# A change to a kernel

A Trainium2 kernel in Tile. Each change is traced through the code before it is run; then its result is given, and at the end why.

## The inputs

From the reference program:

~~~python
D_MODEL = 2048
BATCH = 1
SEQ = 256
DEPTH = 1
N_MIXERS = 2
HEAD_DIM = 128
GDN_QK_HEADS = D_MODEL // HEAD_DIM
GDN_V_HEADS = 2 * GDN_QK_HEADS
GDN_CONV = 4
GDN_CHUNK = 64
GDN_DQK = GDN_QK_HEADS * HEAD_DIM
GDN_DV = GDN_V_HEADS * HEAD_DIM
GDN_CONV_CH = 2 * GDN_DQK + GDN_DV
GDN_IN = GDN_CONV_CH + GDN_DV + 2 * GDN_V_HEADS
NSA_Q_HEADS = D_MODEL // HEAD_DIM
NSA_KV_HEADS = NSA_Q_HEADS // 4
NSA_GROUP = NSA_Q_HEADS // NSA_KV_HEADS
N_BRANCH = 3
CMP_LEN = 32
CMP_STRIDE = 16
SLC_LEN = 64
SLC_TOP = 16
WINDOW = 512
NSA_QBLOCK = 64
NSA_DQ = NSA_Q_HEADS * HEAD_DIM
NSA_DKV = NSA_KV_HEADS * HEAD_DIM
NSA_IN = NSA_DQ + 6 * NSA_DKV + NSA_Q_HEADS * N_BRANCH
_FF_RAW = -(-8 * D_MODEL // 3)
D_FF = -(-_FF_RAW // 256) * 256
ROPE_THETA = 10000.0
POS_OFFSET_MAX = 32768
LN_EPS = 1e-5
NORM_EPS = 1e-6
ALPHA_DN = (2 * DEPTH) ** 0.25
BETA_DN = (8 * DEPTH) ** -0.25
CHUNK = 64
CONV_WIDTH = D_MODEL
CONV_K = 3
SSM_WIDTH = D_MODEL // 2
SSM_GROUP = 16
SSM_STATE = 64
def setup_inputs(seed=0):
    out = dict(first_inputs(seed))
    for name, value in second_inputs(seed + 1).items():
        if name != "x":
            out[name + "_2"] = value
    return out
def setup_inputs(seed=0):
    import zlib
    import numpy as np
    out = dict(_drawn_inputs(seed))
    spreads = {}
    factors = {'mod_b': 4.884,
     'ln_b': 3.617,
     'gdn_norm_w': 3.353,
     'norm_g_2': 5.887,
     'a_re_2': 64.0,
     'a_im_2': 64.0,
     'log_dt_2': 64.0,
     'b_re_2': 64.0,
     'b_im_2': 64.0,
     'c_re_2': 64.0,
     'c_im_2': 64.0,
     'b_glu_2': 200.0,
     'final_g_2': 22.039,
     'd_skip_2': 4.817,
     'w_glu_2': 7.005,
     'w_out_b_2': 4.262}
    for name, (base, spread) in spreads.items():
        noise = np.random.default_rng([zlib.crc32(name.encode()), seed]).standard_normal(out[name].shape)
        drawn = base * np.exp(spread * noise) if base else spread * noise
        out[name] = __import__('jax').numpy.asarray(drawn.astype(out[name].dtype))
    for name, factor in factors.items():
        out[name] = (out[name] * factor).astype(out[name].dtype)
    return out
~~~

## The kernel

This version passes the check below. Parts that the changes do not touch are left out, as marked.

~~~python
import math
from contextlib import ExitStack
import numpy as np
import concourse.bass as bass
import concourse.tile as tile
from concourse import mybir
F32 = mybir.dt.float32
F32R = mybir.dt.float32r
I32 = mybir.dt.int32
AF = mybir.ActivationFunctionType
OP = mybir.AluOpType
T = 256
D = 2048
KD = D // 128
# ... lines 15 to 17 left out
HG = NV // NG
# ... lines 19 to 22 left out
LN_EPS = 1e-5
NORM_EPS = 1e-6
# ... lines 25 to 46 left out
FFN_KO = [("gu", f + h * KF) for f in range(KO // 2) for h in range(2)]
TWO_KO = [IN2["u"] + i for i in range(8)] + [IN2[n] + f for f in range(2) for n in ("v", "cg", "bg", "za")][:6]
def plan():
    units = []
    def add(blocks):
        for i in range(0, len(blocks), U):
            units.append(blocks[i:i + U])
    def outer(name, fts):
        for kt in range(KD):
            add([(name, kt, ft) for ft in fts])
    add([("gi", kt, ft) for kts in START_K for tiles in START for _, ft in tiles for kt in kts])
    add([("gi", kt, ft) for _, ft in REST for kt in range(KD)])
    for a in (0, 16):
        add([("go", kt, ft) for ft in range(KD) for kt in range(a, a + 16)])
    outer("gu", [ft for _, ft in FFN_KO])
    for g in range(2):
        f0 = KO // 2 if g == 0 else FG
        add([("gu", kt, f + h * KF) for f in range(f0, FG * (g + 1)) for h in range(2) for kt in range(KD)])
        add([("gd", kt, ft) for ft in range(KD) for kt in range(FG * g, FG * (g + 1))])
    outer("wi", TWO_KO)
    add([("wi", kt, IN2[n] + f) for f in range(1, 16) for n in ("v", "cg", "bg", "za")
         if IN2[n] + f not in TWO_KO for kt in range(KD)])
    add([b for f in range(8) for b in [("wg", kt, f) for kt in range(8)]
         + [("wi", kt, IN2["zb"] + f) for kt in range(KD)]])
    add([b for f in range(16) for b in [("wi", kt, IN2["ga"] + f) for kt in range(KD)]
         + [("wa", kt, f) for kt in range(16)] + [("wi", kt, IN2["gb"] + f) for kt in range(KD)]
         + [("wb", kt, f) for kt in range(8)]])
    add([("wo", kt, f) for f in range(16) for kt in range(16)])
    return units
def rsqrt(nc, pool, dst, src, n, name):
# ... lines 77 to 81 left out
    v.tensor_scalar(i, src.bitcast(I32), 1, None, op0=OP.logical_shift_right)
    v.tensor_scalar(y.bitcast(I32), i, -1.0, 1597463007.0, op0=OP.mult, op1=OP.add)
    v.tensor_scalar(h, src, -0.5, None, op0=OP.mult)
    for k in range(3):
        v.tensor_tensor(t, y, y, op=OP.mult)
        v.tensor_tensor(t, t, h, op=OP.mult)
        v.scalar_tensor_tensor(dst if k == 2 else y, t, 1.5, y, op0=OP.add, op1=OP.mult)
EXP_C = [1.0 / math.factorial(k) for k in range(9)]
def exp_exact(nc, pool, dst, src, like, name):
# ... lines 91 to 97 left out
    X, N, P, I = view(x), view(n), view(p), view(i)
    v.tensor_scalar(X, src, -87.0, 88.0, op0=OP.max, op1=OP.min)
# ... lines 100 to 108 left out
    v.tensor_scalar(I, I, 23, None, op0=OP.logical_shift_left)
    v.scalar_tensor_tensor(dst, P, 1.0, I.bitcast(F32), op0=OP.add, op1=OP.mult)
class Scratch:
    def __init__(self, tile_, first):
        self.t, self.i = tile_, first
    def tile(self, shape, dtype, name=None):
        v = self.t[:shape[0], self.i, :int(np.prod(shape[1:]))]
        self.i += 1
        return v if dtype == F32 else v.bitcast(dtype)
class Timed:
    def __init__(self, eng, name, K):
        self.eng, self.name, self.K = eng, name, K
    def __getattr__(self, fn):
        f = getattr(self.eng, fn)
        def call(*a, **k):
            f(*a, **k)
            return self.K.spent(self.name, fn, a, k)
        self.__dict__[fn] = call
        return call
class Engines:
    def __init__(self, nc, K):
# ... lines 130 to 137 stand in the diff
        self.nc = Engines(tc.nc, self)
        self.t = {n: 0.0 for n in ("tensor", "vector", "scalar", "gpsimd", "dma")}
        self.cur = None
        self.slots, self.slot_of, self.nslot = [0.0] * 5, {}, 0
        self.units = plan()
        self.off = np.cumsum([0] + [len(u) * 128 * 128 for u in self.units])
        pool = lambda **k: ctx.enter_context(tc.tile_pool(**k))
        self.const = pool(name="const", bufs=1)
        self.wpool = pool(name="wpool", bufs=1)
        self.big = pool(name="big", bufs=1)
        self.psum = pool(name="psum", bufs=1, space=bass.MemoryType.PSUM)
        self.dram = pool(name="dram", bufs=1, space=bass.MemoryType.DRAM)
        self.PF, self.RAW, self.WB = 8, 6, 5
        self.loaded = self.split_done = 0
        self.raw, self.hl = {}, {}
        self.u, self.b = -1, 0
        self.gens = []
        self.flags, self.released, self.there = {}, {}, {}
        self.m_open = []
        self.nfront = 0
        self.alive = {}
    def load_to(self, n):
        n = min(n, len(self.units))
        while self.loaded < n:
# ... lines 162 to 165 left out
            src = bass.AP(tensor=w.tensor, offset=w.offset + int(self.off[u]),
                          ap=[[nb * 128, 128], [1, nb * 128]])
            self.nc.sync.dma_start(r[:, :nb].rearrange("p b f -> p (b f)"), src)
            self.raw[u] = r
            self.loaded += 1
    def split_to(self, n):
        n = min(n, len(self.units))
        while self.split_done < n:
# ... lines 174 to 180 left out
            now, c = self.t["tensor"], nb * 128
            vec = max(now, self.t["vector"]) + 0.13 + c * 0.00105
            eng = self.nc.vector if vec <= max(now, self.t["gpsimd"]) + 0.12 + c * 0.0022 else self.nc.gpsimd
            eng.tensor_tensor(l[:, :nb], r[:, :nb], h[:, :nb].bitcast(F32), op=OP.subtract)
# ... lines 185 to 199 left out
    def mm3(self, ps, key, xh, xl, start, stop):
        h, l = self.block(key)
        t = self.nc.tensor
        t.matmul(ps, lhsT=h, rhs=xh, start=start, stop=False, skip_group_check=True)
        t.matmul(ps, lhsT=h, rhs=xl, start=False, stop=False, skip_group_check=True)
        t.matmul(ps, lhsT=l, rhs=xh, start=False, stop=stop, skip_group_check=True)
    def job(self, ps, name, ft, kts, xh, xl, clear=True):
        for i, kt in enumerate(kts):
            self.mm3(ps, (name, kt, ft), xh(kt), xl(kt), clear and i == 0, i == len(kts) - 1)
    def spent(self, name, fn, a, k):
        t = self.t
        out = a[0] if a else k.get("out")
        n = int(np.prod(out.shape[1:]))
        names = [x.tensor.name for x in a + tuple(k.values()) if hasattr(x, "tensor")]
        after = max([self.there.get(x, 0.0) for x in names[name == "tensor":]])
# ... lines 215 to 218 left out
        else:
            if name == "tensor":
                rhs = k.get("rhs", out)
# ... lines 222 to 230 left out
            t[name] = max(after, t[name]) + c
            end = t[name] + lat
            for x in names:
                if x in self.slot_of:
                    self.slots[self.slot_of[x]] = max(self.slots[self.slot_of[x]], end)
        self.there[out.tensor.name] = end
# ... lines 237 to 246 stand in the diff
        now = t["tensor"]
# ... lines 248 to 254 stand in the diff
                except StopIteration:
                    if self.gens.index(s) < self.nfront:
                        self.nfront -= 1
                    self.gens.remove(s)
                    break
                finally:
                    self.cur = None
                if c is None:
                    break
    def idle(self, done, what):
        n = 0
        while not done():
            t0, g0 = dict(self.t), len(self.gens)
            self.step()
            if self.t == t0 and len(self.gens) == g0:
                self.t["tensor"] += 0.3
            n += 1
            assert n < 20000, (what, [s.gen.__name__ for s in self.gens])
    def drain(self):
        self.idle(lambda: all(s.low for s in self.gens), "drain")
    def at(self, t):
        self.cur.ready = max(self.cur.ready, t)
    def ahead(self, dst, src, eng=None):
        r = self.cur.ready
        t = (eng or self.nc.sync).dma_start(dst, src)
        self.cur.ready = r
        return t
    def get(self, tag, n):
        while self.alive.get(tag, 0) >= n:
            yield None
        self.alive[tag] = self.alive.get(tag, 0) + 1
        rel = self.released.setdefault(tag, [0.0] * n)
        t = rel.pop(0)
        if self.cur and t > self.cur.ready:
            self.at(t)
            yield 1
    def put(self, tag, k=1):
        self.alive[tag] -= k
        self.released[tag] += [self.cur.ready if self.cur else self.t["tensor"]] * k
    def flag(self, key):
        self.flags[key] = self.cur.ready if self.cur else self.t["tensor"]
    def wait(self, *keys):
        while not all(k in self.flags for k in keys):
            yield None
        t = max([self.flags[k] for k in keys], default=0.0)
        if t > self.cur.ready:
            self.at(t)
            yield 1
    def need(self, *keys):
        self.idle(lambda: all(k in self.flags for k in keys), keys)
        self.t["tensor"] = max(self.t["tensor"], *[self.flags[k] for k in keys])
    def ps_m(self, shape=(128, 2, T), name="psm", readers=1):
# ... lines 307 to 309 left out
        self.m_open.append([readers])
# ... lines 311 to 314 left out
    def ps_s(self, shape=(128, 512), name="pss"):
        p = self.psum.tile(list(shape), F32, tag="s", name=name, bufs=5)
        self.slot_of = {n: i for n, i in self.slot_of.items() if i != self.nslot % 5}
        self.slot_of[p[:].tensor.name] = self.nslot % 5
        self.nslot += 1
        return p
# ... lines 321 to 323 left out
    def constants(self):
        nc, A, c = self.nc, self.A, self.const
        def get(name, shape, eng=None):
            t = c.tile(shape, F32, name="c_" + name)
            (eng or nc.scalar).dma_start(t[:], A[name])
            return t
        self.cvec = get("cvec", [128, KD])
        self.modb = get("modb", [128, 6, KD])
        self.ident = get("ident", [128, 128])
        self.mask = get("mask", [128, 128])
        nc.vector.tensor_scalar(self.mask[:], self.mask[:], 8192.0, -8192.0, op0=OP.mult, op1=OP.add)
        self.convw = get("convw", [128, 64, 4])
        self.small = get("small", [128, 1])
# ... lines 337 to 340 left out
        self.lng = get("lng", [128, 2, KD])
        self.lnb = get("lnb", [128, 2, KD])
        self.gains = get("gains", [128, 2, KD])
        self.convw2 = get("convw2", [128, 16, 3])
        self.s5d = get("s5d", [128, 8])
        self.bglu = get("bglu", [128, 8])
        nc.vector.tensor_scalar(self.bglu[:], self.bglu[:], 0.5, None, op0=OP.mult)
        self.s5r = c.tile([128, 32], F32, name="s5r")
        self.s5tab = self.dram.tile([8, 2, 128, 4, T], F32, name="s5tab")
        self.s5bt = self.dram.tile([2, 128, 8, 128], F32, name="s5bt")
        self.sums = c.tile([128, 4], F32, name="sums")
        self.ones = c.tile([128, 128], F32, name="ones")
        nc.vector.memset(self.ones[:], 1.0)
        self.cond = c.tile([128, KD], F32, name="cond")
        nc.scalar.activation(self.cond[:], self.cvec[:], AF.Silu)
        self.modv = c.tile([128, 6, KD], F32, name="modv")
        nc.vector.tensor_scalar(self.modb[:, 1], self.modb[:, 1], 1.0, None, op0=OP.add)
        nc.vector.tensor_scalar(self.modb[:, 2], self.modb[:, 2], 1.0, None, op0=OP.add)
        nc.vector.tensor_scalar(self.modb[:, 4], self.modb[:, 4], 1.0, None, op0=OP.add)
        nc.vector.tensor_scalar(self.modb[:, 5], self.modb[:, 5], 1.0, None, op0=OP.add)
    def modulate(self, sp):
# ... lines 362 to 364 left out
        def load(i):
            kt, q = divmod(i, 4)
            if kt < KD:
                m = sp.tile([128, 4, 256], F32, tag="mod", name="mod", bufs=9)
                mods[i] = m, self.ahead(m[:], self.A["moda"][kt, :, 4 * q:4 * q + 4])
                if q == 3:
                    xs[kt] = sp.tile([128, T], F32, tag="x", name="x", bufs=3)
                    self.ahead(xs[kt][:], self.A["xt"][:, kt])
# ... lines 373 to 375 left out
        for kt in range(KD):
            two = [sp.tile([128, 256], F32, tag="two", name="two", bufs=4) for _ in range(2)]
            acc = [sp.tile([128, 256], F32, tag="acc", name="acc", bufs=4) for _ in range(2)]
            for q in range(4):
                m, t = mods.pop(4 * kt + q)
                self.at(t)
                yield 1
                load(4 * kt + q + 6)
# ... lines 384 to 394 left out
            x = xs.pop(kt)
            g.tensor_tensor(two[0][:], two[0][:], acc[1][:], op=OP.add)
            yield 1
            ps = self.ps_s((128, 2, 128))
            for s in range(2):
                for i, a in enumerate((acc[0], two[0])):
                    nc.tensor.matmul(ps[:, s], lhsT=a[:, 128 * s:128 * s + 128], rhs=self.ones[:],
                                     start=i == 0, stop=i == 1, skip_group_check=True)
            mv = self.modv
            for s in (1, 0):
                v.tensor_tensor(mv[:, s, kt:kt + 1], ps[:, 1 - s, 0:1], self.modb[:, s, kt:kt + 1], op=OP.add)
            sc, sh = mv[:, 1, kt:kt + 1], mv[:, 0, kt:kt + 1]
            nc.scalar.activation(self.hk(kt), x[:], AF.Identity, bias=sh, scale=sc)
            hf = sp.tile([128, T], F32, tag="hf", name="hf", bufs=2)
            v.tensor_scalar(hf[:], x[:], sc, sh, op0=OP.mult, op1=OP.add)
            v.tensor_tensor(self.lk(kt), hf[:], self.hk(kt).bitcast(F32), op=OP.subtract)
            self.flag(("h", kt))
            yield 1
    def gather(self, tiles, dst, ps, ent, first, last):
        if first:
            self.nc.scalar.activation(dst, ps, AF.Copy)
        else:
            self.nc.vector.tensor_tensor(dst, ps, dst, op=OP.add)
        self.ps_done(ent)
        if last:
            for i, (kind, ft) in enumerate(tiles):
                self.front(self.consumer(kind, ft, dst[:, i], None))
            yield 1
    def gdn(self):
        nc, tc = self.nc, self.tc
        self.acts("x")
        hk, lk = self.hk, self.lk
# ... lines 427 to 435 left out
        for g in list(range(ZLEAD)) + [NG - 1]:
            self.hold("og", OGB)
            self.og[g] = self.ogp.tile([128, HG, T], F32, tag="og", name="og", bufs=OGB)
        for tiles in START:
            kind, ft = tiles[0]
            if kind == "ba":
                self.place.append(self.og[NG - 1][:, 0:1])
            elif kind == "z":
                g, i = divmod(ft - 64, HG)
                self.place.append(self.og[g][:, i:i + 2])
            else:
                i = ft % 16
                self.hold("qk", QKB)
                self.qk[i] = self.qkp.tile([128, 2, T], F32, tag="qk", name="qk", bufs=QKB)
                self.place.append(self.qk[i][:])
        start = tc.tile_pool(name="start", bufs=1)
        sp = start.__enter__()
        self.load_to(2)
        self.add(self.modulate(sp))
        for n, kts in enumerate(START_K):
            self.need(*[("h", kt) for kt in kts])
            if n == len(START_K) - 1:
                exp_exact(nc, sp, self.nal, self.nal, ([128, NV], lambda t: t[:]), "e2")
# ... lines 459 to 461 left out
                self.gp = gctx.enter_context(tc.tile_pool(name="gdn", bufs=1))
                self.add(self.gemv((2, 3, 4, 5)), low=True)
# ... lines 464 to 467 left out
                self.add(self.g_solve(), free=True)
            for tiles, dst in zip(START, self.place):
                ps = self.ps_m()
                for i, (kind, ft) in enumerate(tiles):
                    self.job(ps[:, i], "gi", ft, kts, hk, lk, i == 0)
                self.front(self.gather(tiles, dst, ps[:, :len(tiles)], self.m_open[-1], n == 0,
# ... lines 474 to 478 left out
    def hold(self, tag, n):
        for _ in self.get(tag, n):
# ... lines 481 to 509 left out
    def conv_v(self, ps, ent, ft):
# ... lines 511 to 516 left out
        yield from self.wait("gates")
# ... lines 518 to 533 left out
        while g not in self.og:
# ... lines 535 to 594 left out
    def g_decay(self, g):
        nc = self.nc
        yield from self.wait("rows", ("kq", g - 1) if g else "rows")
        E = self.gp.tile([128, HG, 2, 128], F32, tag="E", name="E")
        b = self.bgd
        src = bass.AP(tensor=b.tensor, offset=b[:].offset + HG * g * T, ap=[[0, 128], [1, HG * T]])
# ... lines 601 to 613 left out
    def g_kq(self, g):
# ... lines 615 to 617 left out
        yield from self.wait(*[(k, q0 + i) for k in "kq" for i in range(2)])
        yield from self.get("cols", 5)
        yield from self.get("sq", 1)
        sq = self.gp.tile([128, 2, 2, T], F32, tag="sq", name="sq")
# ... lines 622 to 635 left out
        yield from self.wait("gates")
        cl = self.gp.tile([128, 4, HG, 2], F32, tag="cl", name="cl", bufs=5)
        hs = slice(HG * g, HG * g + HG)
        for s in range(2):
            rk = r[:, s, 0, :, None].to_broadcast([128, 2, 2])
# ... lines 641 to 660 left out
        EB = self.gp.tile([128, HG, 2, 128], F32, tag="sq", name="EB")
# ... lines 662 to 664 left out
        yield from self.wait(("E", g))
# ... lines 666 to 702 left out
    def g_solve(self):
# ... lines 704 to 722 left out
        for g in range(NG):
# ... lines 724 to 728 left out
            yield from self.wait(("kq", g))
# ... lines 730 to 753 left out
    def relayout(self, g):
        yield from self.get("TT", 1)
        TT = self.gp.tile([128, 8, 64], F32, tag="TT", name="TT")
        for b in range(2):
            src = bass.AP(tensor=self.xd.tensor, offset=self.xd[:].offset + b * 4096,
# ... lines 759 to 763 left out
    def g_chain(self, g):
# ... lines 765 to 767 left out
        yield from self.wait(("solve", g), ("chain", g - 1) if g else ("solve", g), *[("v", h) for h in hs])
# ... lines 769 to 777 left out
        for s in range(2):
            rr = [self.bv[h][:, s] for h in hs]
# ... lines 780 to 831 left out
        sq = gp.tile([128, 2, HG, 128], F32, tag="sq", name="osq")
# ... lines 833 to 837 left out
        f = gp.tile([128, 2, HG], F32, tag="of", name="of")
# ... lines 839 to 852 left out
        yield from self.wait(*[("z", h) for h in hs])
        og = self.og[g]
        for i0 in range(0, HG, 2):
            p = self.ps_s((128, 2, T))
# ... lines 857 to 863 left out
        self.put("cols")
        self.flag(("chain", g))
    def gemv(self, vecs, chunk=256, kb=2):
# ... lines 867 to 869 left out
        jobs = [(vec, c, k) for vec in vecs for c in range(D // chunk) for k in range(0, KD, kb)]
        raws = {}
        def load(i):
            if i < len(jobs):
                vec, c, k = jobs[i]
                r = pool.tile([128, kb, chunk], F32, tag="mraw", name="mraw", bufs=4)
                w = slice(c * chunk, (c + 1) * chunk)
# ... lines 877 to 879 left out
        for i, (vec, c, k) in enumerate(jobs):
            load(i + 2)
            r, t = raws.pop(i)
            if k == 0:
                acc, acc2 = [pool.tile([128, chunk], F32, tag="macc", name="macc", bufs=2) for _ in range(2)]
# ... lines 885 to 897 left out
            p = self.ps_s((128, n, 128))
            for j in range(n):
                nc.tensor.matmul(p[:, j], lhsT=acc[:, j * 128:(j + 1) * 128], rhs=self.ones[:],
                                 start=True, stop=True)
            w = slice(n * c, n * c + n)
            v.tensor_tensor(self.modv[:, vec, w], p[:, :, 0], self.modb[:, vec, w], op=OP.add)
            if c == D // chunk - 1:
                self.flag(("mod", vec))
    def gdn_out(self):
# ... lines 907 to 909 left out
        self.need(("mod", 2))
        def split(g, h, l):
            nc.scalar.activation(h[:], self.og[g][:], AF.Copy)
            v.tensor_tensor(l[:], self.og[g][:], h[:].bitcast(F32), op=OP.subtract)
            self.put("og")
            del self.og[g]
        def evict(half, f, ps, ent):
            r = self.rk(f)
            v.scalar_tensor_tensor(r, ps, self.modv[:, 2, f:f + 1], r, op0=OP.mult, op1=OP.add)
            self.ps_done(ent)
            self.flag(("r", half, f))
# ... lines 921 to 923 left out
        def fetch(q):
            yield from self.get("og", OGB)
# ... lines 926 to 930 left out
            self.flag(("x", q))
            yield 1
        for half in range(2):
# ... lines 934 to 936 left out
            else:
                self.need(("chain", NG - 1))
# ... lines 939 to 943 left out
                self.front(self.centre(pp, 0, [("r", 1, f) for f in range(8)]))
            for g in range(4):
                self.need(("chain", 4 * half + g))
# ... lines 947 to 950 left out
            for f in range(KD):
# ... lines 952 to 954 left out
                if half == 0:
                    self.need(("x", f // 4))
                self.front(evict(half, f, ps[:, 0], self.m_open[-1]))
        self.need(("mod", 3), ("mod", 4))
# ... lines 959 to 963 left out
        self.hq, self.lq = [[self.big.tile([128, 4, T], F32R, tag="act%s%d" % (p, q), name=name + p)
                             for q in range(4)] for p in "hl"]
    def hk(self, k):
        return self.hq[k // 4][:, k % 4]
    def lk(self, k):
        return self.lq[k // 4][:, k % 4]
    def rk(self, k):
        return self.r[k // 4][:, k % 4]
    def centre(self, pool, which, keys):
        yield from self.wait(*keys)
        nc = self.nc
        nc.vector.memset(self.sums[:], 0.0)
        p = self.ps_s((128, T))
        for k in range(8):
            nc.tensor.matmul(p[:], lhsT=self.ones[:], rhs=self.rk(k), start=k == 0, stop=k == 7)
        self.mid = pool.tile([128, T], F32, tag="mid", name="mid")
        nc.scalar.activation(self.mid[:], p[:], AF.Copy, scale=2.0 / D)
        self.flag(("mid", which))
        yield 1
        for q, eng in enumerate((nc.vector, nc.gpsimd)):
            eng.tensor_tensor(self.r[q][:], self.r[q][:], self.bcast(self.mid, 4, T), op=OP.subtract)
        yield 1
        for k in range(8):
            yield from self.tile_sums(pool, which, k)
    def centred(self, pool, which, k):
        if k < 8:
            return
        yield from self.wait(("mid", which))
        self.nc.vector.tensor_tensor(self.rk(k), self.rk(k), self.mid[:], op=OP.subtract)
        yield from self.tile_sums(pool, which, k)
    def tile_sums(self, pool, which, k, mean=True):
        nc = self.nc
        yield from self.get("sqt", 2)
        sq = pool.tile([128, T], F32, tag="sqt", name="sqt", bufs=2)
        nc.scalar.activation(sq[:], self.rk(k), AF.Square)
        yield 1
        p = self.ps_s((128, 4))
        for i in range(0 if mean else 2, 4):
            src = (self.rk(k), sq[:])[i // 2]
            nc.tensor.matmul(p[:, i:i + 1], lhsT=src[:, i % 2 * 128:i % 2 * 128 + 128], rhs=self.ones[:, 0:1],
                             start=i == (0 if mean else 2), stop=i == 3, skip_group_check=True)
        self.put("sqt")
        w = slice(0 if mean else 2, 4)
# ... lines 1007 to 1018 stand in the diff
        if n == 4:
            v.tensor_scalar(c[:, 0:2], self.sums[:, 0:2], 1.0 / D, None, op0=OP.mult)
            v.tensor_tensor(r[:, 2:4], c[:, 0:2], c[:, 0:2], op=OP.mult)
            v.tensor_tensor(c[:, 2:4], c[:, 2:4], r[:, 2:4], op=OP.subtract)
# ... lines 1023 to 1052 stand in the diff
        nc, tc = self.nc, self.tc
        v = nc.vector
        with tc.tile_pool(name="ffn", bufs=1) as fp:
# ... lines 1056 to 1068 stand in the diff
            ah = fp.tile([128, FG, T], F32R, name="ah")
            al = fp.tile([128, FG, T], F32R, name="al")
            def act(f, ps, ent):
                yield from self.get("sg", 3)
                sg = fp.tile([128, T], F32, tag="sg", name="sg", bufs=3)
                nc.scalar.activation(sg[:], ps[:, 0], AF.Silu)
                v.tensor_tensor(sg[:], sg[:], ps[:, 1], op=OP.mult)
# ... lines 1076 to 1079 left out
                self.put("sg")
                self.flag(("act", f))
                yield 1
            def down(half, f, ps, ent):
                r = self.rk(f)
                v.scalar_tensor_tensor(r, ps, self.modv[:, 5, f:f + 1], r, op0=OP.mult, op1=OP.add)
                self.ps_done(ent)
                self.flag(("d", half, f))
# ... lines 1088 to 1090 left out
            for f, (ps, ent) in enumerate(first):
                self.front(act(f, ps, ent))
            self.add(self.s5_setup(fp))
            for g in range(2):
                for f in range(KO // 2 if g == 0 else FG, FG * (g + 1)):
                    ps = self.ps_m()
                    for h in range(2):
                        self.job(ps[:, h], "gu", f + h * KF, range(KD), self.hk, self.lk)
                    self.front(act(f, ps, self.m_open[-1]))
                self.need(*[("act", f) for f in range(FG * g, FG * (g + 1))])
                self.need(("mod", 5))
                if g:
                    self.front(self.centre(fp, 1, [("d", 1, f) for f in range(8)]))
                for f in range(KD):
# ... lines 1105 to 1107 left out
                    self.front(down(g, f, ps[:, 0], self.m_open[-1]))
            self.drain()
    def s5_setup(self, pool):
# ... lines 1111 to 1113 left out
        col = lambda name: pool.tile([128, 32], F32, tag="s5" + name, name="s5" + name)
# ... lines 1115 to 1121 left out
        are, aim = prm[:, 0], prm[:, 1]
# ... lines 1123 to 1131 left out
        TH, N, CK, SK = [new()[:, :].rearrange("p (j k) -> p j k", k=8) for _ in range(4)]
# ... lines 1133 to 1166 left out
        for part in range(2):
# ... lines 1168 to 1174 left out
            for h in range(2):
                w = slice(64 * h, 64 * h + 64)
# ... lines 1177 to 1179 left out
            for f4 in range(2):
                p = self.ps_s((128, 4, 128))
# ... lines 1182 to 1208 left out
    def s5_scan(self, pool):
# ... lines 1210 to 1216 left out
        for part in range(2):
            t = pool.tile([128, 4, T], F32, tag="tab", name="btf", bufs=4)
            tf = t[:].rearrange("p a b -> p (a b)")
            nc.sync.dma_start(tf, self.s5bt[part].rearrange("p f c -> p (f c)"))
            hf = bth[:, part].rearrange("p f c -> p (f c)")
            nc.scalar.activation(hf, tf, AF.Copy)
            v.tensor_tensor(btl[:, part].rearrange("p f c -> p (f c)"), tf, hf.bitcast(F32), op=OP.subtract)
        self.bth, self.btl, self.CZ = bth, btl, CZ
        self.tab, self.py = {}, {}
        def table(q):
            self.tab[q] = []
            for i in range(2):
                t = pool.tile([128, 4, T], F32, tag="tab", name="tab", bufs=4)
                nc.sync.dma_start(t[:], self.s5tab[q, i])
                self.tab[q].append(t)
        table(0)
        yield 1
        for f in range(8):
            yield from self.wait(("u", f), *([("y", f - 1)] if f > 1 else []))
            if f + 1 < 8:
                yield from self.wait(*([("y", f - 1)] if f else []))
                table(f + 1)
            for r in range(4):
                self.add(self.s5_tile(pool, f, r))
                yield from self.wait(("s5", 4 * f + r - 1) if f or r else ("u", f))
    def s5_tile(self, pool, f, r):
# ... lines 1243 to 1245 left out
        rows = slice(32 * r, 32 * r + 32)
        C, S = [t[:, r] for t in self.tab[f]]
        p = self.ps_s((128, 2, T))
        for part in range(2):
            h, l = self.bth[rows, part, f], self.btl[rows, part, f]
            for i, (w, x) in enumerate(((h, self.uh), (h, self.ul), (l, self.uh))):
                nc.tensor.matmul(p[:, part], lhsT=w, rhs=x[rows, f], start=i == 0 and part == 0, stop=i == 2,
                                 skip_group_check=True)
        yield from self.get("sx", 2)
# ... lines 1255 to 1266 left out
        self.flag(("s5", j))
# ... lines 1268 to 1274 left out
        if r == 0:
            self.py[f] = self.ps_s((128, T))
# ... lines 1277 to 1279 left out
        if r < 3:
            self.put("sx")
# ... lines 1282 to 1286 left out
        nc.scalar.activation(t1, u, AF.Square)
# ... lines 1288 to 1291 left out
        self.put("sx")
        self.flag(("y", f))
        yield 1
    def second(self, out):
# ... lines 1296 to 1301 left out
        self.ul = tp.tile([128, 8, T], F32R, tag="ul", name="ul")
        sp_ = tc.tile_pool(name="s5", bufs=1)
        sp = sp_.__enter__()
        self.uf = sp.tile([128, 8, T], F32, name="uf")
        rr = tp.tile([128, T], F32, name="rr")
        planes = self.scales(1, LN_EPS)
# ... lines 1308 to 1348 stand in the diff
            v.tensor_tensor(self.uf[:, w], ps, self.bcast(rr, 2, T), op=OP.mult)
            ent[0] = 0
            nc.scalar.activation(self.uh[:, w], self.uf[:, w], AF.Copy)
            v.tensor_tensor(self.ul[:, w], self.uf[:, w], self.uh[:, w].bitcast(F32), op=OP.subtract)
            self.flag(("u", f))
            self.flag(("u", f + 1))
            yield 1
        def scaled(gen, f, ps, ent):
            yield from self.get("scl", 2)
            t = sp.tile([128, 2, T], F32, tag="glu", name="scl", bufs=2)
            v.tensor_tensor(t[:], ps, self.bcast(rr, 2, T), op=OP.mult)
            ent[0] = 0
            yield 1
            yield from gen(f, t, [0])
            self.put("scl")
        def conv_in(f, ps, ent):
            yield from self.get("pc", 2)
            p = sp.tile([128, T], F32, tag="cp", name="cp", bufs=2)
# ... lines 1367 to 1375 left out
            self.put("pc")
            self.flag(("cv", f))
            yield 1
        def conv_gate(f, ps, ent):
            yield from self.wait(("cv", f))
            yield from self.get("sz", 2)
            sz = sp.tile([128, T], F32, tag="sz", name="sz", bufs=2)
# ... lines 1383 to 1388 left out
            self.put("sz")
            self.flag(("ya", f))
            yield 1
        for i, (ps, ent) in enumerate(first):
            if i < 4:
                self.front(take_u(2 * i, ps[:], ent))
            else:
# ... lines 1396 to 1402 stand in the diff
                    continue
                ps = self.ps_m()
                for h in range(2):
                    self.job(ps[:, h], "wi", IN2[names[h]] + f, range(KD), hk, lk)
                self.front((conv_in if w == 0 else conv_gate)(f, ps, self.m_open[-1]))
        self.need(*[("y", f) for f in range(8)])
        ybh = sp.tile([128, 8, T], F32R, tag="bth", name="ybh")
        ybl = sp.tile([128, 8, T], F32R, tag="btl", name="ybl")
        for q in range(2):
            w = slice(4 * q, 4 * q + 4)
# ... lines 1413 to 1417 left out
        def glu(f, ps, ent):
            t = sp.tile([128, 2, T], F32, tag="glu", name="glu", bufs=2)
# ... lines 1420 to 1428 left out
            self.flag(("y2", f))
            yield 1
        for f in range(8):
            ps = self.ps_m()
            self.job(ps[:, 0], "wg", f, range(8), lambda k: ybh[:, k], lambda k: ybl[:, k])
            self.job(ps[:, 1], "wi", IN2["zb"] + f, range(KD), hk, lk)
            self.front(glu(f, ps, self.m_open[-1]))
        self.need(*[("ya", f) for f in range(16)], *[("y2", f) for f in range(8)])
        self.drain()
        sp_.__exit__(None, None, None)
        with tc.tile_pool(name="last", bufs=1) as lp:
            yah = lp.tile([128, KD, T], F32R, name="yah")
            yal = lp.tile([128, KD, T], F32R, name="yal")
            mh = lp.tile([128, KD, T], F32R, name="mh")
            ml = lp.tile([128, KD, T], F32R, name="ml")
            for q in range(4):
                w = slice(4 * q, 4 * q + 4)
# ... lines 1446 to 1448 left out
            def gated(f, w, ps, ent):
                yield from self.get("gt", 3)
                t = lp.tile([128, T], F32, tag="gt", name="gt", bufs=3)
# ... lines 1452 to 1462 left out
                self.put("gt", 2)
                self.flag(("m", f))
                yield 1
            for f in range(16):
                ps = self.ps_m()
                self.job(ps[:, 0], "wi", IN2["ga"] + f, range(KD), hk, lk)
                self.job(ps[:, 1], "wa", f, range(16), lambda k: yah[:, k], lambda k: yal[:, k])
                self.front(gated(f, 0, ps, self.m_open[-1]))
                ps = self.ps_m()
                self.job(ps[:, 0], "wi", IN2["gb"] + f, range(KD), hk, lk)
                self.job(ps[:, 1], "wb", f, range(8), lambda k: y2h[:, k], lambda k: y2l[:, k])
                self.front(gated(f, 1, ps, self.m_open[-1]))
            self.need(*[("m", f) for f in range(16)])
            self.drain()
            v.memset(self.sums[:], 0.0)
            def last(f, ps, ent):
                r = self.rk(f)
                v.tensor_tensor(r, ps, r, op=OP.add)
                self.ps_done(ent)
                yield from self.tile_sums(lp, 2, f, mean=False)
                nc.scalar.activation(r, r, AF.Copy, scale=self.gains[:, 1, f:f + 1])
            for f in range(16):
                ps = self.ps_m()
                self.job(ps[:, 0], "wo", f, range(16), lambda k: mh[:, k], lambda k: ml[:, k])
                self.front(last(f, ps[:, 0], self.m_open[-1]))
            self.drain()
            b = self.scales(2, NORM_EPS)
            rr = lp.tile([128, T], F32, name="rl")
            nc.scalar.activation(rr[:], b[:, 0], AF.Copy)
            for q in range(4):
                r = self.r[q]
                if q == 1:
                    nc.gpsimd.tensor_tensor(r[:], r[:], self.bcast(rr, 4, T), op=OP.mult)
# ... lines 1496 to 1500 left out
def emit(tc, A, out, stop=None, dbg=None):
    nc = tc.nc
    with ExitStack() as ctx:
        ctx.enter_context(tc.manual_schedule())
        K = Kernel(ctx, tc, A, stop, dbg)
        K.gvp = ctx.enter_context(tc.tile_pool(name="gvp", bufs=1))
        K.cpool = ctx.enter_context(tc.tile_pool(name="cpool", bufs=2))
        K.ogp = ctx.enter_context(tc.tile_pool(name="ogp", bufs=1))
# ... lines 1509 to 1528 left out
def blocks_of(inp):
    src = {n: np.asarray(inp[k])[0] for n, k in
           (("gi", "gdn_w_in"), ("go", "gdn_w_out"), ("gu", "ffn_w_gu"), ("gd", "ffn_w_down"), ("wi", "w_in_2"),
            ("wg", "w_glu_2"), ("wa", "w_out_a_2"), ("wb", "w_out_b_2"), ("wo", "w_o_2"))}
    units = plan()
    n = sum(len(u) for u in units)
    flat = np.empty(n * 128 * 128, np.float32)
    o = 0
    for u in units:
        view = flat[o:o + len(u) * 16384].reshape(128, len(u), 128)
        for i, (name, kt, ft) in enumerate(u):
            w = src[name][kt * 128:(kt + 1) * 128, ft * 128:(ft + 1) * 128]
# ... lines 1541 to 1547 left out
def arrays(inp):
# ... lines 1549 to 1554 left out
    a["modb4"] = np.ascontiguousarray(g["mod_w"][0].reshape(KD, 128, 6, D)[:, :, 2:].transpose(2, 1, 0, 3))
# ... lines 1556 to 1599 left out
~~~

## The check

Each version is built for the chip and then run in the instruction-level simulator with its race detector on. The run must end, and the outputs must be finite and agree with the reference within bounds. A version can fail by a data race, a semaphore race, a deadlock, NaN or inf, wrong values, a read of memory that it has not written, or a refusal by the build. The simulator fills memory that was never written with NaN and refuses most reads of bytes that still belong to an earlier tile. Tile gives a tile its slot at its first write; tiles of one tag take their slots in the order in which the code first writes them, while other ready work may be reordered; a deadlock over slots is found when the kernel is built. The race detector takes semaphore waits and drains, with what follows from them, as order. Queue order serves between TensorE's matmuls and transposes, except in the row-tile case below; on another engine it does not order a compute instruction's write after an earlier compute instruction's read, whatever the distance. It also counts as data races, when nothing orders them, two engines on one PSUM bank and 32-partition quadrant, reads included; two matmuls from different row tiles of one tiling mode into one bank and quadrant; and two Pool instructions in which different Q7 cores both read or both write the same 16 partitions, the cores being counted from each operand's start partition. A wait on an engine's compute instruction covers its earlier compute instructions. Most reads of SBUF or PSUM bytes last written under another tensor's name are refused, padding included.

## Change 1, to the kernel above

~~~diff
--- before.py
+++ after.py
@@ -130,8 +130,8 @@
         for n in ("tensor", "vector", "scalar", "gpsimd", "sync"):
             setattr(self, n, Timed(getattr(nc, n), n, K))
 class Side:
-    def __init__(self, gen, low, t, free=False):
-        self.gen, self.low, self.ready, self.free = gen, low, t, free
+    def __init__(self, gen, low, t, free=False, ps=True):
+        self.gen, self.low, self.ready, self.free, self.ps = gen, low, t, free, ps
 class Kernel:
     def __init__(self, ctx, tc, A, stop=None, dbg=None):
         self.ctx, self.tc, self.A, self.stop, self.dbg = ctx, tc, A, stop, dbg or {}
@@ -237,10 +237,10 @@
         if self.cur:
             self.cur.ready = max(self.cur.ready, end)
         return end
-    def add(self, gen, low=False, free=False):
-        self.gens.append(Side(gen, low, self.t["tensor"], free))
-    def front(self, gen):
-        self.gens.insert(self.nfront, Side(gen, False, self.t["tensor"]))
+    def add(self, gen, low=False, free=False, ps=True):
+        self.gens.append(Side(gen, low, self.t["tensor"], free, ps))
+    def front(self, gen, ps=True):
+        self.gens.insert(self.nfront, Side(gen, False, self.t["tensor"], False, ps))
         self.nfront += 1
     def step(self, lag=2.0):
         t = self.t
@@ -248,7 +248,7 @@
         for s in list(self.gens):
             lim = now + (1.0 if s.low else lag)
             while s.ready <= now and (s.free or t["vector"] <= lim and (s.low or t["scalar"] <= lim)
-                                      and max(self.slots[(self.nslot + i) % 5] for i in range(2)) <= now):
+                                      and (not s.ps or max(self.slots[(self.nslot + i) % 5] for i in range(2)) <= now)):
                 self.cur = s
                 try:
                     c = next(s.gen)
@@ -1007,12 +1007,16 @@
         nc.vector.tensor_tensor(self.sums[:, w], self.sums[:, w], p[:, w], op=OP.add)
         self.flag(("sum", which, k))
         yield 1
-    def scales(self, which, eps, dst=None):
+    def scales(self, which, eps):
+        self.need(*[("sum", which, k) for k in range(KD)])
+        b = self.ps_s((128, 2, T))
+        for _ in self.factors(which, eps, b):
+            pass
+        return b
+    def factors(self, which, eps, b):
         nc = self.nc
         v = nc.vector
         n = 4 if which < 2 else 2
-        if which < 3:
-            self.need(*[("sum", which, k) for k in range(KD)])
         c = self.cpool.tile([128, 4], F32, tag="ncol", name="ncol")
         r = self.cpool.tile([128, 4], F32, tag="nrs", name="nrs")
         v.tensor_scalar(c[:, 2:4], self.sums[:, 2:4], 1.0 / D, eps, op0=OP.mult, op1=OP.add)
@@ -1023,30 +1027,28 @@
         rsqrt(nc, self.cpool, r[:, 0:2], c[:, 2:4], 2, "rn")
         if n == 4:
             v.tensor_tensor(r[:, 2:4], c[:, 0:2], r[:, 0:2], op=OP.mult)
-        b = self.ps_s((128, 2, T)) if dst is None else dst
+        yield 1
         for i in range(n):
             nc.tensor.transpose(b[:, i // 2, i % 2 * 128:i % 2 * 128 + 128],
                                 r[:, i:i + 1].to_broadcast([128, 128]), self.ident[:])
-        return b
+        yield 1
     def normalize(self, k, which, b):
         r = self.rk(k)
         self.nc.vector.tensor_tensor(r, r, b[:, 0], op=OP.mult)
         self.nc.vector.tensor_tensor(r, r, b[:, 1], op=OP.subtract)
+        yield 1
         self.nc.scalar.activation(r, r, AF.Identity, scale=self.lng[:, which, k:k + 1],
                                   bias=self.lnb[:, which, k:k + 1])
-    def outer(self, name, fts, prep, hooks={}):
+    def outer(self, name, fts, prep):
         ko = [self.ps_m(readers=2) for _ in range(3)] + [self.ps_s((128, 2, T)) for _ in range(4)]
-        prep(0)
-        prep(1)
+        for k in range(KD):
+            self.front(prep(k), ps=False)
         for kt in range(KD):
-            for k in (2 * kt + 2, 2 * kt + 3):
-                if k < KD:
-                    prep(k)
-            if kt in hooks:
-                hooks[kt]()
+            self.need((name, kt))
             for i in range(KO):
                 self.mm3(ko[i // 2][:, i % 2], (name, kt, fts[i]), self.hk(kt), self.lk(kt),
                          kt == 0 and i % 2 == 0, kt == KD - 1)
+            self.flag((name, "used", kt))
         ent = self.m_open[-3:] + [[2] for _ in range(4)]
         return list(zip(ko, ent))
     def ffn(self):
@@ -1056,13 +1058,18 @@
             self.acts("f")
             planes = self.scales(0, LN_EPS)
             def prep(k):
-                self.normalize(k, 0, planes)
+                yield from self.normalize(k, 0, planes)
+                yield 1
+                yield from self.get("hf", 2)
                 r = self.rk(k)
                 s, b = self.modv[:, 4, k:k + 1], self.modv[:, 3, k:k + 1]
                 nc.scalar.activation(self.hk(k), r, AF.Identity, bias=b, scale=s)
                 hf = fp.tile([128, T], F32, tag="hf", name="hf", bufs=2)
                 v.tensor_scalar(hf[:], r, s, b, op0=OP.mult, op1=OP.add)
+                yield 1
                 v.tensor_tensor(self.lk(k), hf[:], self.hk(k).bitcast(F32), op=OP.subtract)
+                self.put("hf")
+                self.flag(("gu", k))
             first = self.outer("gu", [ft for _, ft in FFN_KO], prep)
             for q in range(4):
                 v.tensor_scalar(self.r[q][:], self.r[q][:], ALPHA, None, op0=OP.mult)
@@ -1308,41 +1315,44 @@
         def operand(k, t):
             s = self.gains[:, 0, k:k + 1]
             nc.scalar.activation(self.hk(k), t, AF.Copy, scale=s)
+            yield 1
             v.scalar_tensor_tensor(self.lk(k), t, s, self.hk(k).bitcast(F32), op0=OP.mult, op1=OP.subtract)
         def prep(k):
-            self.normalize(k, 1, planes)
-            operand(k, self.rk(k))
-        hold = {}
-        def square(q):
-            def run():
-                if q == 0:
-                    hold["p"] = self.ps_s((128, 2, T))
-                p = hold["p"]
+            yield from self.normalize(k, 1, planes)
+            yield 1
+            yield from operand(k, self.rk(k))
+            self.flag(("wi", k))
+        def factors():
+            yield from self.wait(*[("wi", k) for k in range(KD)])
+            p = self.ps_s((128, 2, T))
+            for q in range(4):
                 s4 = sp.tile([128, 4, T], F32, tag="tab", name="sq4", bufs=4)
                 nc.scalar.activation(s4[:], self.r[q][:], AF.Square)
+                yield 1
                 for i in range(4):
                     for s in range(2):
                         nc.tensor.matmul(p[:, 0, s:s + 1], lhsT=s4[:, i, s * 128:(s + 1) * 128],
                                          rhs=self.ones[:, 0:1], start=q == 0 and i == 0 and s == 0,
                                          stop=q == 3 and i == 3, skip_group_check=True)
-            return run
-        def factors():
-            p = hold["p"]
+                yield 1
             v.tensor_copy(self.sums[:, 2:4], p[:, 0, 0:2])
-            self.scales(3, NORM_EPS, p[:])
+            yield 1
+            yield from self.factors(3, NORM_EPS, p)
             nc.scalar.activation(rr[:], p[:, 0], AF.Copy)
-        def rebuild(q):
-            def run():
-                for k in range(4 * q, 4 * q + 4):
-                    t = sp.tile([128, T], F32, tag="cp", name="hf", bufs=2)
-                    v.tensor_tensor(t[:], self.rk(k), rr[:], op=OP.mult)
-                    operand(k, t[:])
-            return run
-        hooks = {8 + q: square(q) for q in range(4)}
-        hooks[12] = factors
-        hooks.update({13 + q: rebuild(q) for q in range(3)})
-        first = self.outer("wi", TWO_KO, prep, hooks)
-        rebuild(3)()
+            self.flag("rr")
+        def rebuild(k):
+            yield from self.wait("rr", ("wi", "used", k // 4 * 4 + 3))
+            yield from self.get("hf", 2)
+            t = sp.tile([128, T], F32, tag="cp", name="hf", bufs=2)
+            v.tensor_tensor(t[:], self.rk(k), rr[:], op=OP.mult)
+            yield 1
+            yield from operand(k, t[:])
+            self.put("hf")
+            self.flag(("s", k))
+        self.add(factors(), ps=False)
+        for k in range(KD):
+            self.add(rebuild(k), ps=False)
+        first = self.outer("wi", TWO_KO, prep)
         self.ya = [self.ogp.tile([128, 4, T], F32, tag="og", name="ya", bufs=OGB) for _ in range(4)]
         def take_u(f, ps, ent):
             w = slice(f, f + 2)
@@ -1396,7 +1406,10 @@
                 f, w = divmod(i - 4, 2)
                 self.front(scaled(conv_in if w == 0 else conv_gate, f, ps[:], ent))
         self.add(self.s5_scan(sp))
-        hk, lk = self.hk, self.lk
+        def hk(k):
+            self.need(("s", k))
+            return self.hk(k)
+        lk = self.lk
         for f in range(1, 16):
             for w, names in enumerate((("v", "cg"), ("bg", "za"))):
                 if IN2[names[0]] + f in TWO_KO:
~~~

### Trace

1. Hunks in order.
 - `Side`, `add`, `front` and `step` gain `ps`. With `ps=False`, the test on the next two "s" slots is skipped.
 - `scales` now needs the sums, takes `b` from `ps_s`, and exhausts the generator `factors`.
 - `normalize` becomes a generator. `outer` fronts sixteen `prep(k)` generators, needs `(name, kt)` and flags `(name, "used", kt)`.
 - The ffn `prep` adds `get("hf", 2)`/`put("hf")` around tag "hf" and flags `("gu", k)`.
 - In `second`, `operand`, `prep`, `factors` and `rebuild(k)` are generators. They touch tags "tab" and "cp", `rr`, one "s" bank, and `hk`/`lk`. The hooks and the synchronous `rebuild(3)()` go.
 - Local `hk(k)` first needs `("s", k)`.

2. `scales`: does allocating `b` earlier alter the rotation? No `step` stands between `self.ps_s((128, 2, T))` and the transposes, and `factors` takes no other "s" tile. `self.cur` is None in the main flow, and nothing printed in `factors` uses it. With `which=3`, n is 2, so only `b[:, 0]` receives transposes, after `v.tensor_copy(self.sums[:, 2:4], p[:, 0, 0:2])` has read the sums. The values match the old order.

3. "s" slots during "wi": call planes tile n. The four ko tiles are n+1 to n+4, and p is n+5, which is the slot of planes. Could p be taken while a `prep` still reads planes? `factors` starts with `wait(*[("wi", k) for k in range(KD)])`, and each flag follows both vector reads in `normalize`. Before `second`, `self.drain()` ended the other non-low generators, and `s5_scan` is not printed before `outer`. p fits.

4. ffn `prep`: trips 0, 1 and 2. Trips 0 and 1 take `get("hf", 2)`; trip 2 yields None until trip 0 runs `self.put("hf")`, which follows its last read by `v.tensor_tensor(self.lk(k), hf[:], ...)`. Sixteen gets meet sixteen puts, so the count is 0 afterwards. The third hf tile is first written after the last read of the first. `self.need((name, kt))` puts `prep(kt)` before the matmuls of kt, including kt=15.

5. `rr`: `take_u` has no wait on "rr" and reads `self.bcast(rr, 2, T)`. Can it run before `factors` writes it? A `prep` costs three vector operations of 256 columns, about 1.2 us, so sixteen need about 20 us plus splits. One kt is 14 blocks of 3 matmuls, about 4.6 us, and sixteen take about 74 us. The preps lie at the front of the list, so they end near kt 5 to 7. Four squares, 32 small matmuls and the rsqrt should then end by about kt 10. This rests on steps taken inside `block`, whose lines are left out. The missing wait is a weak point, not a shown failure.

6. `rebuild(k)` against the matmuls: k=0 waits for `("wi", "used", 3)`, k=7 for 7, k=15 for 15. The flags are set after the matmuls are issued, so the overwrites of `hk(k)` stand after the old readers in the code, and Tile records that order. In `job`, `xh(kt)` is evaluated before `xl(kt)`, so `need(("s", k))` covers the rebuilt `lk` also. For k=12 to 15 the rebuild can begin only after `outer` has issued kt=15.

7. Which tile does it hold? `t = sp.tile([128, T], F32, tag="cp", name="hf", bufs=2)`, guarded by `get("hf", 2)`. `conv_in` has `p = sp.tile([128, T], F32, tag="cp", name="cp", bufs=2)`, guarded by `get("pc", 2)`. Tag "cp" has two slots in pool `sp`, but two separate counters admit two tiles each, so up to four. Do the two users overlap? Formerly `rebuild(3)()` issued all its operations before any `front(scaled(...))`. That is gone.

8. The list after `outer`: `first` has seven entries. i=0 to 3 become `take_u`; i=4 gives conv_in f=0, i=5 conv_gate f=0, i=6 conv_in f=1. These are fronted, ahead of rebuild 12 to 15. The main loop then starts a job with k=0 to 11 already rebuilt, and blocks at k=12 on `need(("s", 12))`, which steps everything. Both sets therefore live at once.

9. Hand run. `step` advances a generator while `s.ready <= now`; an operation moves `ready` to its end, normally beyond now, so the next generator gets its turn at each yield. After the take_u operations, scaled(conv_in 0) issues its multiply by rr and yields. Rebuild 12 takes cp tile 1 (slot A), writes it and yields. Rebuild 13 takes tile 2 (slot B) and yields; rebuild 14 is stopped by "hf". On a later step the fronted scaled(conv_in 0) comes before rebuild 12: its "pc" counter is 0, so it takes cp tile 3, due on slot A. Tile 1 still owes the ScalarE read in `operand` and, one yield later, the VectorE read by `scalar_tensor_tensor`.

10. Is that only a delay? Tile 3's first write must wait for tile 1's release, which needs reads issued later in the code. If that write, or a following consumer of p, is on VectorE or ScalarE, the in-order queue stands in front of the owed reads, so each waits for the other. The exact engine and yields are in left-out lines of `conv_in`.

11. Other interleavings: suppose the vector lag keeps rebuild 12 out until conv_in 0 owns slot A. Rebuild 12 then takes slot B, and rebuild 13 asks for slot A while p may still owe reads. The same cycle appears wherever p lives across a yield, which `get("pc", 2)` suggests. Only one user finishing wholly before the other starts would avoid it, and no printed wait asks for that.

12. Remaining: `factors` uses "tab" with four squares; `s5_scan` takes more "tab" tiles later. A clash would need `factors` to be late, as in step 5. `gens` entries with `ps=False` do not touch PSUM allocation otherwise.

13. Weighing: the early read of `rr` needs an improbable schedule. The third "cp" tile with two unfinished ones follows from fronted conv_in running beside rebuild 12 to 15, and a cycle over slots is found at build, before any value is seen. The forecast is a deadlock, with doubt left by the hidden body of `conv_in`.

Verdict before the run: it deadlocks (chance of passing: 14 in 100).

### Result

The version deadlocked.

~~~text
DeadlockException: Deadlock detected!
Tile cp_27793 (needed by I-27794, InstActivation from kernel.py::124) is waiting for a slot of tag 'cp' (without tag= or offset=, a tile's tag is its name) of pool 's5' (bufs=2); all of that tag's slots are held by hf_27789, hf_27791.
Tile tab_27844 (needed by I-27845, InstDMACopy from kernel.py::124) is waiting for a slot of tag 'tab' (without tag= or offset=, a tile's tag is its name) of pool 's5' (bufs=4); all of that tag's slots are held by btf_27803, btf_27807, tab_27811, tab_27813.
If the tiles on a line above must be live at the same time, raise bufs= for their tag or give some of them another tag.
  line 1608, in kernel: with tile.TileContext(nc) as tc:
~~~

## Trying a fix

Steps 7 to 9 found it. cp_27793, due for the InstActivation I-27794, is conv_in's tile; hf_27789 and hf_27791 are two rebuild tiles holding both slots of "cp". The tab_27844 line likely follows from that stall. A repair must put both users under one counter, "pc".

~~~diff
--- before.py
+++ after.py
@@ -1343,10 +1343,10 @@
         def rebuild(k):
             yield from self.wait("rr", ("wi", "used", k // 4 * 4 + 3))
-            yield from self.get("hf", 2)
+            yield from self.get("pc", 2)
             t = sp.tile([128, T], F32, tag="cp", name="hf", bufs=2)
             v.tensor_tensor(t[:], self.rk(k), rr[:], op=OP.mult)
             yield 1
             yield from operand(k, t[:])
-            self.put("hf")
+            self.put("pc")
             self.flag(("s", k))
         self.add(factors(), ps=False)
~~~

With one count of two over tag "cp", a third tile is created only after put("pc") follows the last read of an earlier one, so its first write stands behind those reads in every queue. A rebuild waits for nothing else while it holds the count, so it always returns it. No space is added. The unguarded read of rr in take_u, and faults in left-out lines that the build stop hid, remain the risks. Chance of passing: 79 in 100.

The patched version passed the check.

The run confirms that the shared "pc" count cures the fault for the check, though the patched version was not run on a chip. For `conv_in`, "stands behind those reads in every queue" leans on left-out lines up to its `put("pc")`. The try's "must" is too strong: the message also names a larger `bufs=` or another tag, neither of which was tried here. The patch gives up only having more than two tiles of the two kinds open at once, and keeps the change. `take_u` and `scaled` still read `rr` with no printed `wait("rr")`, a place worth guarding.

## Why change 1 failed

The rule: where `tc.manual_schedule()` fixes the order of the engines, users of one tag must together keep no more tiles open than `bufs`, unless no read that frees a slot stands behind the next first write, by its engine's order or by data. Otherwise that write can stand ahead of an owed read on one engine, and under `tc.manual_schedule()`, which the whole kernel runs in, each engine issues its instructions in the order written. Before the change each rebuild was a plain call, so both reads of its tile were issued at once, and `rebuild(3)()` ended before any `scaled` was fronted.

On a chip. The build stops while the instructions are being ordered, so no program exists and nothing reaches a chip.

The trace in hindsight. The verdict before the run was right, and steps 7 to 10 decided it. The message's InstActivation settles the engine that step 10 left open. Step 11's "Only one user finishing wholly before the other starts would avoid it" is false: one open tile of each fits two slots, and the patched version limits only the total. Step 12's "do not touch PSUM allocation otherwise" is false of `factors`, added with `ps=False`: it calls `self.ps_s((128, 2, T))`, as step 3 says. Step 5 rested on timing estimates and left-out lines; `take_u` has no printed wait on "rr" in the patched version either, and that version passes. Which rebuilds were open, as step 9 numbers them, the message does not give.

To carry over. When straight-line code becomes interleaved generators under `tc.manual_schedule()`, check for each pool tag that all users together keep no more tiles open than `bufs`, as one shared counter ensures, or that no read that frees a slot can stand behind the next first write, by its engine's order or by data.
